# A change to a kernel

A Trainium2 kernel in raw Bass. Each change is traced through the code before it is run; then its result is given, and at the end why.

## The inputs

From the reference program:

~~~python
D_MODEL = 1024
BATCH = 1
SEQ = 1024
DEPTH = 2
DEC_BATCH = 1
DEC_SEQ = 64
PAST_LEN = 128
CHUNK = 64
PLE_DIM = 256
ALPHA = (2 * DEPTH) ** 0.25
BETA = (8 * DEPTH) ** -0.25
NORM_EPS = 1e-5
A_WIDTH = D_MODEL // 2
A_BLOCKS = 8
A_BLOCK_DIM = A_WIDTH // A_BLOCKS
A_CONV = 4
A_C = 8.0
B_HEADS = 4
B_HEAD_DIM = 128
B_WIDTH = B_HEADS * B_HEAD_DIM
B_CONV = 4
C_HEAD_DIM = 64
C_WIDTH = D_MODEL // 2
C_HEADS = C_WIDTH // C_HEAD_DIM
C_DECAY_LORA = 64
C_AAA_LORA = 64
C_GATE_LORA = 128
C_LNX_EPS = 64e-5
C_PROJ = 3 * C_WIDTH + C_DECAY_LORA + C_AAA_LORA + C_GATE_LORA
D_HEADS = 4
D_Q_LORA = 384
D_KV_LORA = 256
D_NOPE = 128
D_ROPE = 64
D_V = 128
D_WIDTH = D_HEADS * D_V
D_PROJ = D_Q_LORA + D_KV_LORA + D_ROPE
MLA_SCALE = (D_NOPE + D_ROPE) ** -0.5
ROPE_THETA = 10000.0
Q_BLOCK = 128
D_FF = 2816
FFN_CONV = 3
IN0 = 2 * A_WIDTH + 4 * B_WIDTH + 2 * B_HEADS
IN1 = C_PROJ + D_PROJ
kernel_name = 'hybrid_streaming_encoder_step'
~~~

The reference program's inputs, by name, type and shape:

~~~text
x_prompt: float32 [1, 1024, 1024]
x_sample: float32 [1, 64, 1024]
state_a_conv: float32 [1, 3, 512]
state_a_h: float32 [1, 512]
state_b_conv: float32 [1, 3, 1536]
state_b_s: float32 [1, 4, 128, 128]
state_c_shift: float32 [1, 1, 1792]
state_c_s: float32 [1, 8, 64, 64]
cache_d_ckv: float32 [1, 128, 256]
cache_d_krope: float32 [1, 128, 64]
state_ffn_conv: float32 [2, 1, 2, 5632]
p_prompt: float32 [2, 1, 1024, 256]
p_sample: float32 [2, 1, 64, 256]
w_in0: float32 [1024, 3080]
a_conv_w: float32 [4, 512]
a_conv_b: float32 [512]
a_w_r: float32 [8, 64, 64]
a_b_r: float32 [512]
a_w_i: float32 [8, 64, 64]
a_b_i: float32 [512]
a_lambda: float32 [512]
b_conv_w: float32 [4, 1536]
b_a_log: float32 [4]
b_dt_bias: float32 [4]
b_norm_g: float32 [128]
w_out0: float32 [1024, 1024]
w_in1: float32 [1024, 2496]
c_mu: float32 [1792]
c_w0: float32 [512]
c_w2: float32 [64, 512]
c_a0: float32 [512]
c_a2: float32 [64, 512]
c_g2: float32 [128, 512]
c_k_k: float32 [512]
c_k_a: float32 [512]
c_r_k: float32 [8, 64]
c_lnx_g: float32 [512]
c_lnx_b: float32 [512]
d_qa_g: float32 [384]
d_w_qb: float32 [384, 768]
d_kva_g: float32 [256]
d_w_kvb: float32 [256, 1024]
w_out1: float32 [1024, 1024]
ln_mix_g: float32 [2, 1024]
ln_mix_b: float32 [2, 1024]
ffn_w_up: float32 [2, 1024, 5632]
ffn_conv_w: float32 [2, 3, 5632]
ffn_conv_b: float32 [2, 5632]
ffn_w_down: float32 [2, 2816, 1024]
ln_ffn_g: float32 [2, 1024]
ln_ffn_b: float32 [2, 1024]
ple_w_gate: float32 [2, 1024, 1024]
ple_b_gate: float32 [2, 1024]
ple_w_proj: float32 [2, 256, 1024]
~~~

## The kernel

This version passes the check below. Parts that the changes do not touch are left out, as marked.

~~~python
def _np():
    import numpy as np
    return np
def column_plan():
    names = [("a_conv_w0", 4), ("a_conv_w1", 4), ("a_conv_w2", 4), ("a_conv_w3", 4)]
    plan, at = {}, 0
    for name, n in [("conv0_w0", 16), ("conv0_w1", 16), ("conv0_w2", 16), ("conv0_w3", 16), ("conv0_b", 16),
                    ("a_b_r", 4), ("a_b_i", 4), ("a_lambda", 4), ("b_norm_g", 1), ("c_mu", 14), ("c_w0", 4), ("c_a0", 4),
                    ("c_k_k", 4), ("c_k_a", 4), ("c_r_k", 4), ("c_lnx_g", 4), ("c_lnx_b", 4), ("d_qa_g", 3), ("d_kva_g", 2)]:
        plan[name] = at
        at += n
    for layer in range(2):
# ... lines 13 to 18 left out
    plan, at = {}, 0
# ... lines 20 to 27 left out
    plan, at = {}, 0
# ... lines 29 to 33 left out
def lay_out(inp):
# ... lines 35 to 74 left out
    w1 = a["w_in1"]
# ... lines 76 to 113 left out
    sp, nsmall = small_plan()
# ... lines 115 to 178 left out
    for at in (3, 0):
        out.append(rows(conv[:, 0:4], at, 3))
    for at in (1, 0):
        out.append(rows(h, at, 1)[0])
    for at in (3, 0):
# ... lines 184 to 186 left out
    for at in (1, 0):
# ... lines 188 to 193 left out
    for at in (2, 0):
        out.append(np.stack([rows(f[:, i * 44:(i + 1) * 44], at, 2) for i in range(2)]))
    return tuple(out)
def build(nc, io, NU):
# ... lines 198 to 206 left out
    sp_, NSMALL = small_plan()
# ... lines 208 to 212 left out
    with ctx:
# ... lines 214 to 221 left out
        SMALL = sb("SMALL", [128, NSMALL])
# ... lines 223 to 231 left out
        PS = ctx.enter_context(nc.psum_tensor("PS", [128, 8, 512], F32))
        def at(name, shape, offset, dt=F32):
            assert offset % 32 == 0
            n = 4
            for x in shape[1:]:
                n *= x
            assert offset + n <= SLAB, (name, offset + n, SLAB)
            return nc.alloc_sbuf_tensor_at(name, shape, dt, offset=base + offset)
# ... lines 240 to 294 left out
        def room(name, shape, dt=F32):
            t, n = at(name, shape, place[0], dt), 4
            for x in shape[1:]:
                n *= x
            place[0] += -(-n // 32) * 32
            return t
        def both(name, *shape):
            return [room("%s%d" % (name, p), [128, *shape]) for p in range(2)]
        LORA = room("LORA", [128, 2, 512])
        WG = room("WG", [128, 2, NT])
        RKV, PREP, BG, NORM = both("RKV", 3, NT), both("PREP", 4, NT), both("BG", 2, NT), both("NORM", NT)
# ... lines 306 to 323 stand in the diff
        place[0] = behind_states
        BGL, SQC, INC = both("BGL", 2, NT), both("SQC", NT), both("INC", NT)
        def small(name, n, first=0):
            return SMALL[:, sp_[name] + first:sp_[name] + first + n]
        IDENT, ONES, UPPER = small("identity", 128), small("ones", 128), small("upper", 128)
# ... lines 329 to 385 left out
        e_pe, e_act, e_dve, f_mean, f_var, f_act, f_dve = [sem(x) for x in (
            "e_pe", "e_act", "e_dve", "f_mean", "f_var", "f_act", "f_dve")]
        f_in = [sem("f_in0"), sem("f_in1")]
        c_ready, lora_in, c_state_in, c_state_set, c_state_out = [sem(x) for x in (
            "c_ready", "lora_in", "c_state_in", "c_state_set", "c_state_out")]
        c_in, c_pe, c_act, c_dve, c_pool = [[sem("%s%d" % (x, p)) for p in range(2)] for x in (
# ... lines 392 to 402 left out
            def at(self, i, name):
                return i * self.count + self.index[name] + 1
# ... lines 405 to 411 left out
        def level_mask(l):
            return small("level", 128, 128 * l)
        G_ACT = Stages("staged", "exps", "ko", "vb", *["w%d" % l for l in range(1, 7)], "v_new", "out")
        def heads_of(x):
            if x.shape[1] == 4:
                return x.unsqueeze(2).to_broadcast([128, 4, 128])
            return x.unsqueeze(1).to_broadcast([128, 4, 128])
        def per_head(bank):
            return PS[:, bank, :].rearrange("p (h n) -> p h n", h=4)
# ... lines 421 to 433 left out
                self.n, self.i = self.start + self.per * count, None
        def banks(slot, width=BW):
            return PS[:, 4 * slot:4 * slot + 4, 0:width]
# ... lines 437 to 444 stand in the diff
                self.count = len(names)
# ... lines 446 to 458 stand in the diff
        F_ACT = Stages("square", "ln", "inv", "affine", "hi")
        F_DVE = Stages("centred", "scaled", "plus", "gated", "lo")
        C_POOL = ChunkStages("a", "b", "v")
        C_SAMPLE = (0, 8)
        def is_sample(j):
            return isinstance(j[0], int) and j == C_SAMPLE
        def starts_set(j):
            return isinstance(j[0], int) and j == (0, 0)
        def is_first(j, p):
            return isinstance(j[0], int) and j == (0, 0) and p == 0
        def other(j, p):
            return (j[0], j[1] - 1) if p == 0 else j
        def chunk_columns(j, p):
            if is_sample(j):
# ... lines 473 to 492 left out
        def stacked(p, n, half):
            return PS[:, 4 * p + n, 256 * half:256 * half + 256].rearrange("p (m n) -> p m n", m=4)
        def pairs_of(x, n=64):
            return x.unsqueeze(1).to_broadcast([x.shape[0], 4, n])
        def half(h):
            return slice(64 * h, 64 * h + 64)
        PAIR_ID, PAIR_ONES = small("pair_identity", 64), small("pair_ones", 128)
# ... lines 500 to 528 left out
        def _(sp):
            sp.dma_start(COL[:, :], io["columns"]).then_inc(params_in, 16)
            sp.dma_start(SMALL[:, :], io["small"]).then_inc(params_in, 16)
            for k in range(8):
                sp.dma_start(X32[:, k, :], io["x"][:, k, :]).then_inc(x_in, 16)
            for s in range(2):
                sp.dma_start(RAW[:, s, :], io["units"][s]).then_inc(raw_in[s], 16)
            def load_units(first, last):
                with sp.Fori(first, last) as i:
                    for s in range(2):
                        sp.wait_ge(unit_split, 2 * i + s - 1)
                        sp.dma_start(RAW[:, s, :], io["units"][ds(2 * i + s, 1), :, :].rearrange("a p n -> p (a n)"))\
                          .then_inc(raw_in[s], 16)
            load_units(1, OUT_UNIT[1] // 2 + 2)
            sp.wait_ge(a_hi, 73)
            sp.dma_start(WG[:, :, :], CROW[12:14, :, :].rearrange("k p n -> p k n")).then_inc(e_wg, 16)
            sp.dma_start(LORA[:, :, :], io["w_lora"]).then_inc(lora_in, 16)
            def load_rows(m):
                sp.dma_start(RKV[m % 2][:, :, :], CROW[0:12, :, :].rearrange("(k m) p n -> m p k n", m=4)[m])\
# ... lines 548 to 550 left out
            for m in range(4):
                sp.wait_ge(e_dve, E_DVE.at(m, "bonus") - 1)
                sp.wait_ge(e_act, E_ACT.at(m, "g") - 1)
                sp.dma_start(PROW.rearrange("(k m) p n -> m p k n", m=4)[m], PREP[m % 2][:, :, :]).then_inc(e_out[m % 2], 16)
                sp.dma_start(BROW.rearrange("(k m) p n -> m p k n", m=4)[m], BG[m % 2][:, :, :]).then_inc(e_out[m % 2], 16)
                if m < 2:
                    load_rows(m + 2)
            for p in range(2):
                sp.wait_ge(e_out[p], 64)
            def load_tokens(p, columns):
                for first, rows_of in ((0, CROW[0:4]), (4, CROW[8:12]), (8, PROW)):
# ... lines 562 to 568 stand in the diff
                for p in range(2):
                    sp.wait_ge(c_pool[p], C_POOL.at((i, 0), "v"))
                    sp.wait_ge(c_dve[p], C_DVE.at((i, 0), "rs"))
                    load_tokens(p, chunk_columns((i, 1), p))
# ... lines 573 to 579 stand in the diff
                sp.dma_start(BGL[m % 2][:, :, :], BROW.rearrange("(k m) p n -> m p k n", m=4)[m]).then_inc(f_in[m % 2], 16)
            load_units(OUT_UNIT[1] // 2 + 2, NU // 2)
            sp.wait_ge(kept_ready, 1)
            sp.dma_start(io["kept"], KEPT[:, :]).then_inc(outs_done, 16)
            sp.wait_ge(outs_done, 16)
        @block.gpsimd
        def _(pool):
            ZERO = EPS[:, 3:4]
            def zeros(h):
                return EPS[half(h), 3:4].unsqueeze(2).to_broadcast([64, 4, 64])
            pool.wait_ge(eps_set, 4)
            def split_units(first, last):
                with pool.Fori(first, last) as i:
                    for s in range(2):
                        pool.wait_ge(raw_in[s], 16 * i + 16)
                        pool.wait_ge(unit_done, 2 * i + s + 1)
                        nc.gpsimd.tensor_tensor(WHI[:, s, :], RAW[:, s, :], ZERO.to_broadcast([128, 1024]), ALU.add)\
                            .then_inc(hi_split, 1)
                        pool.wait_ge(hi_split, 2 * i + s + 1)
                        nc.gpsimd.tensor_tensor(WLO[:, s, :], RAW[:, s, :], WHI[:, s, :], ALU.subtract)\
                          .then_inc(unit_split, 1)
            split_units(0, OUT_UNIT[1] // 2 + 1)
            def c_step(name, j, p):
                if name != "prep1":
                    return
                pool.wait_ge(c_dve[p], C_DVE.at(j, "as"))
                for h in range(2):
                    last = nc.gpsimd.tensor_tensor(A_B[p][half(h), :, half(h)], ARI[p][half(h), :, 0:64], zeros(h), ALU.add)
                last.then_inc(c_pool[p], 1)
                pool.wait_ge(c_dve[p], C_DVE.at(j, "bs"))
                for h in range(2):
                    last = nc.gpsimd.tensor_tensor(B_B[p][half(h), :, half(h)], B_S[p][half(h), :, :], zeros(h), ALU.add)
                last.then_inc(c_pool[p], 1)
                for h in range(2):
                    last = nc.gpsimd.tensor_tensor(V_B[p][half(h), :, half(h)], CIN[p][half(h), 4:8, :], zeros(h), ALU.add)
                last.then_inc(c_pool[p], 1)
            pool.wait_ge(c_ready, 1)
# ... lines 617 to 619 left out
        def _(pe):
# ... lines 621 to 662 left out
            def by_head(bank, lhs, rhs, start=True, stop=True):
                for h in range(4):
                    last = nc.tensor.matmul(PS[:, bank, 128 * h:128 * h + 128], lhs[:, h, :], rhs[:, h, :],
                                            start=start, stop=stop)
                return last
# ... lines 668 to 671 left out
            def prepare(i, p):
# ... lines 673 to 677 left out
                by_head(b + 1, KT[p], KT[p]).then_inc(s, 1)
                by_head(b + 2, KT[p], QT[p]).then_inc(s, 1)
# ... lines 680 to 682 left out
                pe.wait_ge(gdn_dve[p], G_DVE.at(i, "m0"))
                turned(b + 1, LM[p]).then_inc(s, 1)
            def level(l, i, p):
                s, b = gdn_pe[p], 4 * p
                pe.wait_ge(gdn_dve[p], G_DVE.at(i, "m%d" % l))
                by_head(b + 1, LM[p], TT[p]).then_inc(s, 1)
                pe.wait_ge(gdn_act[p], G_ACT.at(i, "w%d" % l))
                by_head(b + 2, TA[p], WW[p]).then_inc(s, 1)
                if l < 6:
                    by_head(b + 3, WW[p], TA[p]).then_inc(s, 1)
            def carry(i, p, before, state):
# ... lines 694 to 696 left out
                by_head(b, KT[p], state).then_inc(s, 1)
                pe.wait_ge(gdn_dve[p], G_DVE.at(i, "r"))
                by_head(b + 1, TT[p], RR[p]).then_inc(s, 1)
# ... lines 700 to 705 left out
                by_head(b + 3, KO[p], VN[p]).then_inc(s, 1)
# ... lines 707 to 881 left out
            def back(i, hh, n):
# ... lines 883 to 886 left out
                nc.tensor.transpose(PS[:, 7, 0:nq], OB[0:nq, g, :], IDENT[0:nq, 0:nq]).then_inc(a_back, 1)
# ... lines 888 to 899 left out
            def c_blocks(out, lhs, rhs, more=()):
                terms = [(lhs, rhs)] + list(more)
                for m in range(4):
                    for n, (l, r) in enumerate(terms):
                        last = nc.tensor.matmul(out[:, m, :], l[:, m, :], r if len(r.shape) == 2 else r[:, m, :],
                                                start=n == 0, stop=n == len(terms) - 1)
                return last
            def c_step(name, j, p):
# ... lines 908 to 922 stand in the diff
                    last.then_inc(s, 1)
# ... lines 924 to 964 stand in the diff
                                            start=True, stop=True)
                return last
            whole = slice(0, 128)
# ... lines 968 to 970 left out
            for m in range(4):
                if m:
                    pe.wait_ge(e_act, E_ACT.at(m - 1, "ln") - 1)
                e_product(m, 0, LORA[0:64, 0, 128 * m:128 * m + 128], WG[:, 0, :], half(0)).then_inc(e_pe, 1)
                if m:
                    pe.wait_ge(e_dve, E_DVE.at(m - 1, "bonus") - 1)
                e_product(m, 1, LORA[64:128, 0, 128 * m:128 * m + 128], WG[:, 0, :], half(1)).then_inc(e_pe, 1)
                pe.wait_ge(e_act, E_ACT.at(m, "w") - 1)
                e_product(m, 2, LORA[:, 1, 128 * m:128 * m + 128], WG[:, 1, :], whole).then_inc(e_pe, 1)
                pe.wait_ge(e_act, E_ACT.at(m, "square") - 1)
                e_product(m, 3, PAIR_ONES, NORM[m % 2], whole).then_inc(e_pe, 1)
                pe.wait_ge(e_dve, E_DVE.at(m, "rkk") - 1)
# ... lines 983 to 989 stand in the diff
                        pe.wait_ge(f_dve, F_DVE.at(m - 1, "centred") - 1)
                    for n in range(NB):
# ... lines 992 to 1003 left out
        def _(act):
# ... lines 1005 to 1050 left out
            act.dma_start(RGW[:, :, :, :], io["w_gates"]).then_inc(gates_in, 16)
# ... lines 1052 to 1094 left out
            act.dma_start(SS[:, :, :], io["s_b"]).then_inc(state_in, 16)
# ... lines 1096 to 1119 left out
            def level(l, i, p):
                act.wait_ge(gdn_pe[p], G_PE.at(i, "w%d" % l))
                nc.scalar.activation(WW[p][:, :, :], per_head(4 * p + 1), ACT.Copy).then_inc(gdn_act[p], 1)
            def carry(i, p, n=128):
# ... lines 1124 to 1126 left out
                nc.scalar.activation(VN[p][:, :, :], per_head(b + 1), ACT.Copy).then_inc(s, 1)
                act.wait_ge(gdn_pe[p], G_PE.at(i, "o"))
                nc.scalar.activation(OT[:, :, ds(t0, n)], per_head(b + 2)[:, :, 0:n], ACT.Copy).then_inc(s, 1)
# ... lines 1130 to 1142 left out
            act.dma_start(io["s_b_p"], SP[:, :, :]).then_inc(state_out, 16)
            act.wait_ge(gdn_dve[0], G_DVE.before(5))
            act.dma_start(io["s_b_s"], SS[:, :, :]).then_inc(state_out, 16)
# ... lines 1146 to 1148 left out
            act.dma_start(XR[:, :, :], io["x"]).then_inc(x_back, 16)
# ... lines 1150 to 1202 left out
            def layer_end(l):
# ... lines 1204 to 1211 left out
                act.dma_start(P32[:, :, :], io["p"][l]).then_inc(p_in, 16)
# ... lines 1213 to 1257 left out
            act.dma_start(ROPE[:, :, :], io["rope"]).then_inc(mla_in, 16)
            act.dma_start(CCK[:, :, :], io["cache_ckv"]).then_inc(cache_in, 16)
            act.dma_start(KRR[:, NT:NK], io["cache_krope"]).then_inc(kr_cache_in, 16)
# ... lines 1261 to 1276 left out
            act.dma_start(io["ckv"], CR[:, :, :]).then_inc(c_out, 16)
            act.wait_ge(kr_done, 1)
            act.dma_start(io["krope"], KRR[0:64, 0:NT]).then_inc(kr_out, 16)
# ... lines 1280 to 1339 left out
            def c_step(name, j, p):
                s = c_act[p]
                level = int(name[1:]) if name[0] in "wt" else 0
                if name == "prep0":
                    act.wait_ge(c_dve[p], C_DVE.at(j, "scan"))
                    nc.scalar.activation(PX[p][:, :, 1:65], CIN[p][:, 12:16, :], ACT.Exp, scale=-DECAY).then_inc(s, 1)
                    nc.scalar.activation(PI_S[p][:, :, :], CIN[p][:, 12:16, :], ACT.Exp, scale=DECAY).then_inc(s, 1)
                elif name == "prep2":
                    act.wait_ge(c_pe[p], C_PE.at(j, "bg"))
                    act.wait_ge(c_dve[p], C_DVE.at(j, "rb"))
                    for h in range(2):
                        last = nc.scalar.activation(BT_B[p][half(h), :, half(h)], per_head(4 * p + 3)[half(h), :, 64:128],
                                                    ACT.Copy, scale=-1.0)
                    last.then_inc(s, 1)
                    act.wait_ge(c_dve[p], C_DVE.at(j, "rk"))
                    for h in range(2):
                        last = nc.scalar.activation(
                            KT_B[p][half(h), :, half(h)].rearrange("p (b m) n -> p b m n", b=2),
                            k_group(p)[half(h), :, :].rearrange("p b (m n) -> p b m n", m=2)[:, :, :, 128:192], ACT.Copy)
# ... lines 1359 to 1395 stand in the diff
            nc.scalar.activation(WG[:, 1, :], WG[:, 1, :], ACT.Sigmoid).then_inc(wg_ready, 1)
            for m in range(4):
                p = m % 2
# ... lines 1399 to 1414 left out
            act.wait_ge(c_ready, 1)
# ... lines 1416 to 1426 left out
            for m in range(4):
                act.wait_ge(f_dve, F_DVE.at(m, "centred") - 1)
                nc.scalar.activation(SQC[m % 2][:, :], CO[:, m, :], ACT.Square).then_inc(f_act, 1)
# ... lines 1430 to 1437 stand in the diff
            act.wait_ge(gate_added, 20)
            act.dma_start(io["y"], Y[:, :, :]).then_inc(y_out, 16)
            act.wait_ge(y_out, 16)
            act.wait_ge(kr_out, 16)
        @block.vector
        def _(dve):
# ... lines 1444 to 1447 left out
            for k in range(8):
                dve.wait_ge(xh_ready, k + 1)
                nc.vector.tensor_tensor(XL[:, k, :], X32[:, k, :], XH[:, k, :], ALU.subtract).then_inc(xl_ready, 1)
            dve.wait_ge(params_in, 32)
            step(nc.vector.tensor_copy(WBAH[:, :], small("w_beta_alpha", 64)))
            nc.vector.tensor_tensor(WBAL[:, :], small("w_beta_alpha", 64), WBAH[:, :], ALU.subtract).then_inc(ba_split, 1)
            with dve.Fori(0, 8) as i:
                step.enter(i, 10)
                for s in range(2):
                    dve.wait_ge(slot_act, 2 * i + s + 7)
                    step(nc.vector.tensor_copy(U0[:, s, S0 - 3:S0],
                                               SMALL[:, ds(sp_["hist_conv0"] + 6 * i + 3 * s, 3)]))
# ... lines 1460 to 1466 left out
                    nc.vector.scalar_tensor_tensor(y, U0[:, s, 1:NT - 3], col_at("conv0_w0", 2 * i + s), y,
                                                   ALU.mult, ALU.add).then_inc(conv_done, 1)
# ... lines 1469 to 1487 left out
            for m in range(4):
# ... lines 1489 to 1508 left out
                nc.vector.tensor_tensor(XL[:, m, 4:NT], MIX[0][:, 4:NT], XH[:, m, 4:NT], ALU.subtract).then_inc(rg_vec, 1)
# ... lines 1510 to 1518 left out
            def prepare(i, p):
# ... lines 1520 to 1522 left out
                nc.vector.tensor_tensor(LM[p][:, :, :], heads_of(UPPER), heads_of(GB[:, ds(g0, 4)]), ALU.mult).then_inc(s, 1)
# ... lines 1524 to 1531 left out
                nc.vector.tensor_tensor(DB[p][:, :, :], per_head(b + 1), DB[p][:, :, :], ALU.mult).then_inc(s, 1)
                step(nc.vector.tensor_tensor(DA[p][:, :, :], DA[p][:, :, :], heads_of(UPPER), ALU.mult))
                dve.wait_ge(gdn_pe[p], G_PE.at(i, "qk"))
                nc.vector.tensor_tensor(DA[p][:, :, :], per_head(b + 2), DA[p][:, :, :], ALU.mult).then_inc(s, 1)
                nc.vector.tensor_tensor(QT[p][:, :, :], QT[p][:, :, :], EG[p][:, :, :], ALU.mult).then_inc(s, 1)
                dve.wait_ge(s, G_DVE.at(i, "lower"))
                nc.vector.tensor_tensor(LM[p][:, :, :], DB[p][:, :, :], heads_of(level_mask(0)), ALU.mult).then_inc(s, 1)
                dve.wait_ge(s, G_DVE.at(i, "m0"))
                nc.vector.tensor_tensor(TA[p][:, :, :], heads_of(IDENT), LM[p][:, :, :], ALU.subtract)
                dve.wait_ge(gdn_pe[p], G_PE.at(i, "m_turned"))
                nc.vector.tensor_tensor(TT[p][:, :, :], heads_of(IDENT), per_head(b + 1), ALU.subtract).then_inc(s, 1)
                dve.wait_ge(s, G_DVE.at(i, "t0"))
                nc.vector.tensor_tensor(LM[p][:, :, :], DB[p][:, :, :], heads_of(level_mask(1)), ALU.mult).then_inc(s, 1)
            def level(l, i, p):
                s, b = gdn_dve[p], 4 * p
                dve.wait_ge(gdn_pe[p], G_PE.at(i, "tt%d" % l))
                nc.vector.tensor_tensor(TT[p][:, :, :], TT[p][:, :, :], per_head(b + 2), ALU.subtract).then_inc(s, 1)
                if l < 6:
                    dve.wait_ge(gdn_pe[p], G_PE.at(i, "ta%d" % l))
                    nc.vector.tensor_tensor(TA[p][:, :, :], TA[p][:, :, :], per_head(b + 3), ALU.subtract).then_inc(s, 1)
                    nc.vector.tensor_tensor(LM[p][:, :, :], DB[p][:, :, :], heads_of(level_mask(l + 1)), ALU.mult)\
                      .then_inc(s, 1)
            def carry(i, p, state):
# ... lines 1555 to 1559 left out
                nc.vector.tensor_tensor(RR[p][:, :, :], RR[p][:, :, :], VB[p][:, :, :], ALU.add).then_inc(s, 1)
# ... lines 1561 to 1564 left out
                nc.vector.tensor_tensor(state[:, :, :], state[:, :, :], per_head(b + 3), ALU.add).then_inc(s, 1)
# ... lines 1566 to 1588 left out
            def o_lo(h):
                dve.wait_ge(xh_ready, 12 + h + 1)
                nc.vector.tensor_tensor(XL[:, 4 + h, :], OT[:, h, :], XH[:, 4 + h, :], ALU.subtract).then_inc(mix_ready[0], 1)
# ... lines 1592 to 1601 left out
            def norm(n):
                dve.wait_ge(ln_mean, 1 + n)
                for k in range(8):
                    nc.vector.scalar_tensor_tensor(rows(Y[:, k, :]), banks(0), -1 / 1024, rows(Y[:, k, :]),
                                                   ALU.mult, ALU.add).then_inc(ln_sub, 1)
# ... lines 1607 to 1658 left out
            def layer_end(l):
# ... lines 1660 to 1666 left out
                with dve.Fori(0, 4) as i:
                    for s in range(2):
                        dve.wait_ge(unit_done, 2 * i + s + first + 3)
                        nc.vector.scalar_tensor_tensor(
                            rows(Y[:, ds(2 * i + s, 1), :].rearrange("p a n -> p (a n)")),
                            rows(XR[:, ds(2 * i + s, 1), :].rearrange("p a n -> p (a n)")), ALPHA, banks(s),
                            ALU.mult, ALU.add).then_inc(out_read, 1)
# ... lines 1674 to 1692 left out
                for j in range(2):
                    nc.vector.tensor_tensor(PL[:, j, :], P32[:, j, :], PH[:, j, :], ALU.subtract).then_inc(p_split, 1)
                norm(2 * l + 1)
                with dve.Fori(0, 4) as i:
                    step.enter(i, 2)
                    for s in range(2):
# ... lines 1699 to 1704 left out
                        nc.vector.tensor_tensor(y, y, SG[s][:, :], ALU.add).then_inc(gate_added, 1)
                step.leave(4)
            layer_end(0)
            for k in range(8):
                dve.wait_ge(x_hi, k + 1)
                nc.vector.tensor_tensor(XL[:, k, :], Y[:, k, :], XH[:, k, :], ALU.subtract).then_inc(x_lo, 1)
            gaps(x_lo, 8, in_ready)
            dve.wait_ge(x_out, 16)
            with dve.Fori(0, 7) as i:
                step.enter(i, 10)
                for s in range(2):
# ... lines 1716 to 1722 left out
                    nc.vector.scalar_tensor_tensor(DX[:, s, 4:NT], DX[:, s, 4:NT], col_at("c_mu", 2 * i + s), U1[:, s, 4:NT],
                                                   ALU.mult, ALU.add).then_inc(shifted, 1)
# ... lines 1725 to 1733 left out
            nc.vector.tensor_tensor(CL[:, :, NT:NK], CCK[:, :, :], CH[:, :, NT:NK], ALU.subtract).then_inc(m_lo, 1)
            for j in range(5):
# ... lines 1736 to 1738 left out
                nc.vector.tensor_tensor(l, x, h, ALU.subtract).then_inc(m_lo, 1)
            def rotate(out, x, slot, tmp, done):
                step(nc.vector.tensor_tensor(rows(tmp), banks(slot), rows(ROPE[:, 1, :]), ALU.mult))
                step(nc.vector.tensor_tensor(out, x, ROPE[:, 0, :], ALU.mult))
                nc.vector.tensor_tensor(out, out, tmp, ALU.add).then_inc(done, 1)
# ... lines 1744 to 1774 left out
            def low_out(i, hh, n):
# ... lines 1776 to 1779 left out
                nc.vector.tensor_tensor(XL[:, m, t0:t0 + own].rearrange("p a n -> p (a n)"), PS[:, 7, 0:own],
                                        XH[:, m, t0:t0 + own].rearrange("p a n -> p (a n)"), ALU.subtract).then_inc(a_hi, 1)
            order = [(hh, n) for hh in range(2) for n in range(STEPS)]
            with dve.Fori(0, 2) as i:
                step.enter(i, 2 * 9 * 2)
                top(i, 0, 0)
                for x, (hh, n) in enumerate(order):
                    if x + 1 < len(order):
                        top(i, *order[x + 1])
                    keys2(i, hh, n)
# ... lines 1790 to 1800 stand in the diff
                r, k, kk, kka = [CIN[p][:, n:n + 4, :] for n in (0, 8, 16, 20)]
                if name == "prep0":
                    dve.wait_ge(c_in[p], 48 * j[0] + 48 + 48 * j[1])
                    decay = CIN[p][:, 12:16, :].rearrange("p m n -> p (m n)")
                    nc.vector.tensor_tensor_scan(decay, RUN[:, :], decay, 0.0, ALU.mult, ALU.add).then_inc(s, 1)
                elif name == "prep1":
                    dve.wait_ge(c_act[p], C_ACT.at(j, "pi"))
                    nc.vector.tensor_tensor(ARI[p][:, :, 0:64], kk, PX[p][:, :, 0:64], ALU.mult).then_inc(s, 1)
                    nc.vector.tensor_tensor(B_S[p][:, :, :], kka, PI_S[p][:, :, :], ALU.mult).then_inc(s, 1)
                    for h in range(2):
                        last = nc.vector.tensor_tensor(K_B[p][half(h), :, half(h)], k[half(h), :, :],
                                                       PI_S[p][half(h), :, :], ALU.mult)
                    last.then_inc(s, 1)
                    nc.vector.tensor_tensor(ARI[p][:, :, 64:128], r, PX[p][:, :, 1:65], ALU.mult).then_inc(s, 1)
                elif name == "prep2":
                    dve.wait_ge(c_pe[p], C_PE.at(j, "l"))
                    level_blocks(0, p).then_inc(s, 1)
                    dve.wait_ge(s, C_DVE.at(j, "lm0"))
                    nc.vector.tensor_tensor(TA_B[p][:, :, :], heads_of(IDENT), LM_B[p][:, :, :], ALU.subtract).then_inc(s, 1)
                    dve.wait_ge(c_pe[p], C_PE.at(j, "bg"))
                    upper = small("pair_upper", 64)
                    nc.vector.scalar_tensor_tensor(RB_S[p][:, :, :], per_head(4 * p + 3)[:, :, 0:64], -1.0, pairs_of(upper),
                                                   ALU.mult, ALU.mult).then_inc(s, 1)
                    for h in range(2):
                        strict = small("pair_strict", 64)[half(h), :].unsqueeze(1).unsqueeze(1).to_broadcast([64, 2, 2, 64])
                        last = nc.vector.tensor_tensor(
                            AK_B[p][half(h), :, half(h)].rearrange("p (b m) n -> p b m n", b=2),
                            k_group(p)[half(h), :, :].rearrange("p b (m n) -> p b m n", m=2)[:, :, :, 0:64], strict, ALU.mult)
                    last.then_inc(s, 1)
                    nc.vector.tensor_tensor(
                        RK_S[p][:, :, :].rearrange("p (b m) n -> p b m n", b=2),
                        k_group(p).rearrange("p b (m n) -> p b m n", m=2)[:, :, :, 64:128],
# ... lines 1833 to 1867 stand in the diff
                p = m % 2
                r, k, v = [RKV[p][:, n, :] for n in range(3)]
                kk, k2, kka, x = PREP[p][:, KKR, :], PREP[p][:, K2R, :], PREP[p][:, KKAR, :], NORM[p][:, :]
# ... lines 1871 to 1875 left out
                nc.vector.scalar_tensor_tensor(k2, kka, -1.0, k, ALU.add, ALU.mult).then_inc(e_dve, 1)
                dve.wait_ge(e_dve, E_DVE.at(m, "k2a") - 1)
                nc.vector.scalar_tensor_tensor(k2, k2, col("c_k_a", m), k, ALU.mult, ALU.add).then_inc(e_dve, 1)
# ... lines 1879 to 1883 left out
                dve.wait_ge(e_pe, E_PE.at(m, "bonus") - 1)
                nc.vector.tensor_tensor(rows(BG[p][:, BONUSR, :]), banks((5 * m + 4) % 2), rows(v), ALU.mult).then_inc(e_dve, 1)
            for p in range(2):
# ... lines 1887 to 1893 stand in the diff
                nc.vector.memset(PX[p][:, :, 0:1], 1.0)
                nc.vector.tensor_copy(ARI[p][:, :, 128:192], pairs_of(PAIR_ID))
            nc.vector.memset(CO[:, :, 0:S0], 0.0)
            nc.vector.memset(CO[:, :, S0 + 64:P0], 0.0)
            nc.vector.engine_nop().then_inc(c_ready, 1)
            dve.wait_ge(c_ready, 1)
            run_chunks(dve, c_step)
            for m in range(4):
                o = CO[:, m, :]
                dve.wait_ge(f_mean, m + 1)
                nc.vector.scalar_tensor_tensor(rows(o), banks(0), -1 / 64, rows(o), ALU.mult, ALU.add).then_inc(f_dve, 1)
# ... lines 1905 to 1908 left out
                nc.vector.tensor_tensor(o, o, BGL[m % 2][:, BONUSR, :], ALU.add).then_inc(f_dve, 1)
# ... lines 1910 to 1912 left out
                nc.vector.tensor_tensor(XL[:, m, :], o, XH[:, m, :], ALU.subtract).then_inc(f_dve, 1)
# ... lines 1914 to 1917 left out
def kernel(**inputs):
# ... lines 1919 to 1923 left out
    arrays, io = {}, {}
    for name, v in lay_out(inputs).items():
        arrays["in_" + name] = v
        io[name] = nc.dram_tensor("in_" + name, v.shape, mybir.dt.float32, kind="ExternalInput").ap()
    for name, shape in outputs().items():
        io[name] = nc.dram_tensor("out_" + name, shape, mybir.dt.float32, kind="ExternalOutput").ap()
# ... lines 1930 to 1932 left out
~~~

## The check

Each version is built for the chip and then run in the instruction-level simulator with its race detector on. The run must end, and the outputs must be finite and agree with the reference within bounds. A version can fail by a data race, a semaphore race, a deadlock, NaN or inf, wrong values, a read of memory that it has not written, or a refusal by the build. The simulator fills memory that was never written with NaN and refuses most reads of bytes that still belong to an earlier tile.

## Change 1, to the kernel above

~~~diff
--- before.py
+++ after.py
@@ -306,18 +306,16 @@
         K2R, SIGR, KKR, KKAR, BONUSR, GR = 0, 1, 2, 3, 0, 1
         place[0] = AR
         RUN = room("RUN", [128, 256])
-        MS = [room("MS%d" % n, [128, 4, 64]) for n in range(2)]
-        MB = room("MB", [128, 4, 128])
+        MB = [room("MB%d" % n, [128, 4, 128]) for n in range(2)]
         behind_states = place[0]
         CIN = both("CIN", 24, 64)
-        A_B, B_B, K_B, V_B, LM_B, W_B, TA_B, AK_B, BT_B, KT_B, VT_B = [both(x, 4, 128) for x in (
-            "A_B", "B_B", "K_B", "V_B", "LM_B", "W_B", "TA_B", "AK_B", "BT_B", "KT_B", "VT_B")]
+        A_B, B_B, K_B, V_B, LM_B, W_B, TA_B, TT_B, AK_B, BT_B, KT_B, VT_B = [both(x, 4, 128) for x in (
+            "A_B", "B_B", "K_B", "V_B", "LM_B", "W_B", "TA_B", "TT_B", "AK_B", "BT_B", "KT_B", "VT_B")]
         ARI = both("ARI", 4, 192)
-        B_S, PI_S, TT_S, W_S, RB_S, RK_S, V_S = [both(x, 4, 64) for x in (
-            "B_S", "PI_S", "TT_S", "W_S", "RB_S", "RK_S", "V_S")]
+        B_S, PI_S, RB_S, RK_S = [both(x, 4, 64) for x in ("B_S", "PI_S", "RB_S", "RK_S")]
         PX = both("PX", 4, 65)
-        TT_B, U_B, X_S, U_S = V_B, K_B, W_S, B_S
-        ZEROED = [x[p] for x in (A_B, B_B, K_B, V_B, LM_B, W_B, AK_B, BT_B, KT_B, VT_B) for p in range(2)] + [MB]
+        U_B, X_B = K_B, W_B
+        ZEROED = [x[p] for x in (A_B, B_B, K_B, V_B, AK_B, BT_B, KT_B) for p in range(2)] + MB
         TAIL = SLAB // 32 * 32
         CO = at("CO", [128, 4, NT], TAIL - 4 * TILE)
         assert place[0] <= TAIL - 4 * TILE, (place[0], TAIL - 4 * TILE)
@@ -437,8 +435,8 @@
         def rows(x, width=BW):
             return x.rearrange("p (b n) -> p b n", n=width)
         C_LEVELS = range(1, 6)
-        FIRST = ["prep0", "prep1", "prep2", "prep3", "w1", "t1", "w2", "t2", "w3"]
-        SECOND = ["t3", "w4", "t4", "w5", "t5", "carry1", "carry2", "carry3", "carry4"]
+        FIRST = ["prep0", "prep1", "prep2", "prep3", "w1", "t1", "w2", "t2"]
+        SECOND = ["w3", "t3", "w4", "t4", "w5", "t5", "carry1", "carry2", "carry3"]
         class ChunkStages:
             def __init__(self, *names):
                 self.index = {n: k + 1 for k, n in enumerate(names)}
@@ -446,13 +444,12 @@
             def at(self, j, name):
                 return j[0] * self.count + (self.index[name] + self.count * j[1])
         C_PE = ChunkStages("l", "kg", "bg", "mt", "vt",
-                           *[x + str(l) for l in C_LEVELS for x in (("lw", "ta", "tt") if l < 5 else ("lw", "tt"))],
-                           "x", "u", "m", "o")
-        C_ACT = ChunkStages("px", "pi", "bt", "kt", "vs", "vt",
-                            *[x + str(l) for l in C_LEVELS for x in ("ws", "wb")[:2 - (l == 5)]], "x", "u", "o", "mb")
+                           *[x + str(l) for l in C_LEVELS for x in (("lw", "tt", "ta") if l < 5 else ("lw", "tt"))],
+                           "x", "u", "o", "m")
+        C_ACT = ChunkStages("px", "pi", "bt", "kt", "vt", *["w%d" % l for l in C_LEVELS], "x", "u", "o")
         C_DVE = ChunkStages("scan", "as", "bs", "kb", "rs", "lm0", "ta0", "rb", "ak", "rk", "tt0", "lm1",
-                            *[x for l in C_LEVELS for x in ["tt%d" % l] + (["ta%d" % l, "lm%d" % (l + 1)] if l < 5 else [])],
-                            "u", "m0", "m")
+                            *[x for l in C_LEVELS for x in (["lm%d" % (l + 1), "tt%d" % l, "ta%d" % l] if l < 5 else ["tt5"])],
+                            "m0", "m")
         E_PE = Stages("w", "a", "g", "norm", "bonus")
         E_ACT = Stages("w", "a", "g", "square", "ln", "inv")
         E_DVE = Stages("kk0", "k2a", "k2", "kk", "b", "rkk", "bonus")
@@ -562,7 +559,9 @@
                     n = rows_of.shape[0]
                     sp.dma_start(CIN[p][:, first:first + n, :], rows_of[:, :, columns].rearrange("a p n -> p a n"))\
                       .then_inc(c_in[p], 16)
-            sp.dma_start(MS[1][:, :, :], io["s_c"]).then_inc(c_state_in, 16)
+            sp.wait_ge(c_ready, 1)
+            for h in range(2):
+                sp.dma_start(MB[1][half(h), :, half(h)], io["s_c"][half(h)]).then_inc(c_state_in, 16)
             for p in range(2):
                 load_tokens(p, chunk_columns((0, 0), p))
             with sp.Fori(0, 7) as i:
@@ -573,7 +572,7 @@
             sp.wait_ge(c_pool[0], C_POOL.at((0, 7), "v"))
             sp.wait_ge(c_dve[0], C_DVE.at((0, 7), "rs"))
             load_tokens(0, chunk_columns(C_SAMPLE, 0))
-            sp.wait_ge(c_act[0], C_ACT.at(C_SAMPLE, "mb"))
+            sp.wait_ge(c_act[0], C_ACT.at(C_SAMPLE, "o"))
             for m in range(4):
                 if m >= 2:
                     sp.wait_ge(f_dve, F_DVE.at(m - 2, "gated") - 1)
@@ -908,15 +907,13 @@
                 b, s = 4 * p, c_pe[p]
                 level = int(name[1:]) if name[0] in "wt" else 0
                 if name == "prep2":
-                    pe.wait_ge(c_pool[p], C_POOL.at(j, "a"))
-                    pe.wait_ge(c_dve[p], C_DVE.at(j, "bs"))
-                    c_blocks(stacked(p, 0, 0), A_B[p], B_S[p]).then_inc(s, 1)
+                    pe.wait_ge(c_pool[p], C_POOL.at(j, "b"))
+                    c_blocks(per_head(b), A_B[p], B_B[p]).then_inc(s, 1)
                     pe.wait_ge(c_dve[p], C_DVE.at(j, "rs"))
                     for m in range(4):
                         last = nc.tensor.matmul(k_group(p)[:, m // 2, 192 * (m % 2):192 * (m % 2) + 192], K_B[p][:, m, :],
                                                 ARI[p][:, m, :], start=True, stop=True)
                     last.then_inc(s, 1)
-                    pe.wait_ge(c_pool[p], C_POOL.at(j, "b"))
                     for m in range(4):
                         last = nc.tensor.matmul(per_head(b + 3)[:, m, :], B_B[p][:, m, :], ARI[p][:, m, 64:192],
                                                 start=True, stop=True)
@@ -924,41 +921,35 @@
                 elif name == "prep3":
                     pe.wait_ge(c_act[p], C_ACT.at(j, "kt"))
                     pe.wait_ge(c_dve[p], C_DVE.at(j, "rk"))
-                    c_blocks(stacked(p, 1, 0), LM_B[p], PAIR_ID).then_inc(s, 1)
+                    c_blocks(per_head(b + 1), LM_B[p], IDENT).then_inc(s, 1)
                     pe.wait_ge(c_pool[p], C_POOL.at(j, "v"))
-                    c_blocks(stacked(p, 2, 0), V_B[p], PAIR_ID).then_inc(s, 1)
+                    c_blocks(per_head(b + 2), V_B[p], IDENT).then_inc(s, 1)
                 elif name[0] == "w":
-                    pe.wait_ge(c_dve[p], C_DVE.at(j, "lm%d" % level))
-                    c_blocks(stacked(p, 1, 0), LM_B[p], TT_S[p]).then_inc(s, 1)
+                    pe.wait_ge(c_dve[p], C_DVE.at(j, "tt%d" % (level - 1) if level > 1 else "lm1"))
+                    c_blocks(per_head(b + 1), LM_B[p], TT_B[p]).then_inc(s, 1)
                 elif name[0] == "t":
+                    if level == 1:
+                        pe.wait_ge(c_act[p], C_ACT.at(j, "vt"))
+                    pe.wait_ge(c_dve[p], C_DVE.at(j, "ta%d" % (level - 1)))
+                    pe.wait_ge(c_act[p], C_ACT.at(j, "w%d" % level))
+                    c_blocks(per_head(b + 2), TA_B[p], W_B[p]).then_inc(s, 1)
                     if level < 5:
-                        pe.wait_ge(c_act[p], C_ACT.at(j, "wb%d" % level))
-                        by_head(b + 3, W_B[p], TA_B[p]).then_inc(s, 1)
-                    else:
-                        pe.wait_ge(c_act[p], C_ACT.at(j, "ws5"))
-                    c_blocks(stacked(p, 2, 0), TA_B[p], W_S[p]).then_inc(s, 1)
+                        c_blocks(per_head(b + 3), W_B[p], TA_B[p]).then_inc(s, 1)
                 elif name == "carry1":
-                    state = MS[is_sample(j)]
                     if is_sample(j):
-                        pe.wait_ge(c_state_in, 16)
+                        pe.wait_ge(c_state_in, 32)
                     elif not is_first(j, p):
                         pe.wait_ge(c_dve[1 - p], C_DVE.at(other(j, p), "m"))
-                    pe.wait_ge(c_act[p], C_ACT.at(j, "vt"))
-                    c_blocks(stacked(p, 1, 0), A_B[p], state, [(AK_B[p], V_S[p])]).then_inc(s, 1)
+                    c_blocks(per_head(b + 1), A_B[p], MB[is_sample(j)], [(AK_B[p], VT_B[p])]).then_inc(s, 1)
                 elif name == "carry2":
                     pe.wait_ge(c_act[p], C_ACT.at(j, "x"))
                     pe.wait_ge(c_dve[p], C_DVE.at(j, "tt5"))
-                    c_blocks(stacked(p, 2, 0), TT_B[p], X_S[p]).then_inc(s, 1)
+                    c_blocks(per_head(b + 2), TT_B[p], X_B[p]).then_inc(s, 1)
                 elif name == "carry3":
                     pe.wait_ge(c_act[p], C_ACT.at(j, "u"))
-                    c_blocks(stacked(p, 3, 0), BT_B[p], U_S[p], [(KT_B[p], V_S[p])]).then_inc(s, 1)
-                    if is_sample(j):
-                        pe.wait_ge(c_state_set, 1)
-                    elif not is_first(j, p):
-                        pe.wait_ge(c_act[1 - p], C_ACT.at(other(j, p), "mb"))
-                    pe.wait_ge(c_dve[p], C_DVE.at(j, "u"))
-                    c_blocks(stacked(p, 1, 0), MB, ARI[p][:, :, 64:128], [(U_B[p], RB_S[p]), (VT_B[p], RK_S[p])])\
+                    c_blocks(stacked(p, 1, 0), MB[is_sample(j)], ARI[p][:, :, 64:128], [(U_B[p], RB_S[p]), (VT_B[p], RK_S[p])])\
                         .then_inc(s, 1)
+                    c_blocks(per_head(b + 3), BT_B[p], U_B[p], [(KT_B[p], VT_B[p])]).then_inc(s, 1)
             def e_product(m, use, lhs, rhs, partitions):
                 for n in range(NB):
                     last = nc.tensor.matmul(PS[:, 4 * ((5 * m + use) % 2) + n, 0:BW], lhs, rhs[partitions, n * BW:(n + 1) * BW],
@@ -983,7 +974,7 @@
                 e_product(m, 4, PAIR_ONES, NORM[m % 2], whole).then_inc(e_pe, 1)
             pe.wait_ge(e_dve, E_DVE.at(3, "bonus") - 1)
             run_chunks(pe, c_step)
-            pe.wait_ge(c_act[0], C_ACT.at(C_SAMPLE, "mb"))
+            pe.wait_ge(c_act[0], C_ACT.at(C_SAMPLE, "o"))
             for m in range(5):
                 if m < 4:
                     if m:
@@ -1359,37 +1350,19 @@
                     last.then_inc(s, 1)
                 elif name == "prep3":
                     act.wait_ge(c_pe[p], C_PE.at(j, "vt"))
-                    nc.scalar.activation(V_S[p][:, :, :], stacked(p, 2, 0), ACT.Copy).then_inc(s, 1)
-                    for h in range(2):
-                        last = nc.scalar.activation(VT_B[p][half(h), :, half(h)], stacked(p, 2, 0)[half(h), :, :], ACT.Copy)
-                    last.then_inc(s, 1)
+                    nc.scalar.activation(VT_B[p][:, :, :], per_head(4 * p + 2), ACT.Copy).then_inc(s, 1)
                 elif name[0] == "w":
                     act.wait_ge(c_pe[p], C_PE.at(j, "lw%d" % level))
-                    nc.scalar.activation(W_S[p][:, :, :], stacked(p, 1, 0), ACT.Copy).then_inc(s, 1)
-                    if level < 5:
-                        for h in range(2):
-                            last = nc.scalar.activation(W_B[p][half(h), :, half(h)], stacked(p, 1, 0)[half(h), :, :], ACT.Copy)
-                        last.then_inc(s, 1)
+                    nc.scalar.activation(W_B[p][:, :, :], per_head(4 * p + 1), ACT.Copy).then_inc(s, 1)
                 elif name == "carry1":
                     act.wait_ge(c_pe[p], C_PE.at(j, "x"))
-                    nc.scalar.activation(X_S[p][:, :, :], stacked(p, 1, 0), ACT.Copy).then_inc(s, 1)
+                    nc.scalar.activation(X_B[p][:, :, :], per_head(4 * p + 1), ACT.Copy).then_inc(s, 1)
                 elif name == "carry2":
                     act.wait_ge(c_pe[p], C_PE.at(j, "u"))
-                    nc.scalar.activation(U_S[p][:, :, :], stacked(p, 2, 0), ACT.Copy).then_inc(s, 1)
+                    nc.scalar.activation(U_B[p][:, :, :], per_head(4 * p + 2), ACT.Copy).then_inc(s, 1)
                 elif name == "carry3":
-                    if is_sample(j):
-                        act.wait_ge(c_state_in, 16)
-                        act.wait_ge(c_pe[1], C_PE.at((0, 7), "o"))
-                        for h in range(2):
-                            last = nc.scalar.activation(MB[half(h), :, half(h)], MS[1][half(h), :, :], ACT.Copy)
-                        last.then_inc(c_state_set, 1)
                     act.wait_ge(c_pe[p], C_PE.at(j, "o"))
                     nc.scalar.activation(CO[:, :, chunk_columns(j, p)], stacked(p, 1, 0), ACT.Copy).then_inc(s, 1)
-                elif name == "carry4":
-                    act.wait_ge(c_dve[p], C_DVE.at(j, "m"))
-                    for h in range(2):
-                        last = nc.scalar.activation(MB[half(h), :, half(h)], MS[is_sample(j)][half(h), :, :], ACT.Copy)
-                    last.then_inc(s, 1)
             act.wait_ge(a_hi, 73)
             act.wait_ge(e_wg, 16)
             nc.scalar.activation(WG[0:64, 0, :], WG[0:64, 0, :], ACT.Tanh).then_inc(wg_ready, 1)
@@ -1430,8 +1403,9 @@
                 f_ln(m)
             for n, (out, p, j) in enumerate((("s_c_p", 1, (0, 7)), ("s_c_s", 0, C_SAMPLE))):
                 act.wait_ge(c_dve[p], C_DVE.at(j, "m"))
-                act.dma_start(io[out], MS[n][:, :, :]).then_inc(c_state_out, 16)
-            act.wait_ge(c_state_out, 32)
+                for h in range(2):
+                    act.dma_start(io[out][half(h)], MB[n][half(h), :, half(h)]).then_inc(c_state_out, 16)
+            act.wait_ge(c_state_out, 64)
             act.wait_ge(f_dve, F_DVE.at(3, "lo") - 1)
             act.dma_start(XR[:, :, :], XROW).then_inc(x_back, 16)
             layer_end(1)
@@ -1790,11 +1764,7 @@
                     low_out(i, hh, n)
             step.leave(2)
             def level_blocks(l, p):
-                for h in range(2):
-                    mask = SMALL[half(h), sp_["level"] + 128 * l + 64 * h:sp_["level"] + 128 * l + 64 * h + 64]
-                    last = nc.vector.tensor_tensor(LM_B[p][half(h), :, half(h)], stacked(p, 0, 0)[half(h), :, :],
-                                                   pairs_of(mask), ALU.mult)
-                return last
+                return nc.vector.tensor_tensor(LM_B[p][:, :, :], per_head(4 * p), heads_of(level_mask(l)), ALU.mult)
             def c_step(name, j, p):
                 s = c_dve[p]
                 level = int(name[1:]) if name[0] in "wt" else 0
@@ -1833,35 +1803,26 @@
                         upper.unsqueeze(1).unsqueeze(1).to_broadcast([128, 2, 2, 64]), ALU.mult).then_inc(s, 1)
                 elif name == "prep3":
                     dve.wait_ge(c_pe[p], C_PE.at(j, "mt"))
-                    nc.vector.tensor_tensor(TT_S[p][:, :, :], pairs_of(PAIR_ID), stacked(p, 1, 0), ALU.subtract).then_inc(s, 1)
+                    nc.vector.tensor_tensor(TT_B[p][:, :, :], heads_of(IDENT), per_head(4 * p + 1), ALU.subtract).then_inc(s, 1)
                     dve.wait_ge(s, C_DVE.at(j, "ta0"))
                     level_blocks(1, p).then_inc(s, 1)
-                elif name == "t5":
-                    dve.wait_ge(c_pe[p], C_PE.at(j, "tt5"))
-                    for h in range(2):
-                        last = nc.vector.tensor_tensor(TT_B[p][half(h), :, half(h)], TT_S[p][half(h), :, :],
-                                                       stacked(p, 2, 0)[half(h), :, :], ALU.subtract)
-                    last.then_inc(s, 1)
+                elif name[0] == "w":
+                    if level < 5:
+                        dve.wait_ge(c_pe[p], C_PE.at(j, "lw%d" % level))
+                        level_blocks(level + 1, p).then_inc(s, 1)
                 elif name[0] == "t":
                     dve.wait_ge(c_pe[p], C_PE.at(j, "tt%d" % level))
-                    nc.vector.tensor_tensor(TT_S[p][:, :, :], TT_S[p][:, :, :], stacked(p, 2, 0), ALU.subtract).then_inc(s, 1)
-                    nc.vector.tensor_tensor(TA_B[p][:, :, :], TA_B[p][:, :, :], per_head(4 * p + 3), ALU.subtract).then_inc(s, 1)
-                    level_blocks(level + 1, p).then_inc(s, 1)
-                elif name == "carry2":
-                    dve.wait_ge(c_act[p], C_ACT.at(j, "u"))
-                    for h in range(2):
-                        last = nc.vector.tensor_copy(U_B[p][half(h), :, half(h)], U_S[p][half(h), :, :])
-                    last.then_inc(s, 1)
+                    nc.vector.tensor_tensor(TT_B[p][:, :, :], TT_B[p][:, :, :], per_head(4 * p + 2), ALU.subtract).then_inc(s, 1)
+                    if level < 5:
+                        dve.wait_ge(c_pe[p], C_PE.at(j, "ta%d" % level))
+                        nc.vector.tensor_tensor(TA_B[p][:, :, :], TA_B[p][:, :, :], per_head(4 * p + 3), ALU.subtract)\
+                            .then_inc(s, 1)
                 elif name == "carry3":
-                    state = MS[is_sample(j)]
-                    if is_sample(j):
-                        dve.wait_ge(c_state_set, 1)
+                    state = MB[is_sample(j)]
                     dve.wait_ge(c_pe[p], C_PE.at(j, "m"))
-                    if not is_first(j, p):
-                        dve.wait_ge(c_act[1 - p], C_ACT.at(other(j, p), "mb"))
-                    nc.vector.tensor_tensor(state[:, :, :], state[:, :, :], stacked(p, 3, 0), ALU.add).then_inc(s, 1)
+                    nc.vector.tensor_tensor(state[:, :, :], state[:, :, :], per_head(4 * p + 3), ALU.add).then_inc(s, 1)
                     dve.wait_ge(s, C_DVE.at(j, "m0"))
-                    nc.vector.tensor_tensor(state[:, :, :], state[:, :, :], PX[p][:, :, 64:65].to_broadcast([128, 4, 64]),
+                    nc.vector.tensor_tensor(state[:, :, :], state[:, :, :], PX[p][:, :, 64:65].to_broadcast([128, 4, 128]),
                                             ALU.mult).then_inc(s, 1)
             dve.wait_ge(a_hi, 73)
             for m in range(4):
@@ -1887,7 +1848,6 @@
                 dve.wait_ge(e_out[p], 64)
             for x in ZEROED:
                 nc.vector.memset(x[:, :, :], 0.0)
-            step(nc.vector.memset(MS[0][:, :, :], 0.0))
             step(nc.vector.memset(RUN[:, :], 1.0))
             nc.vector.memset(RUN[:, :].rearrange("p (c t) -> p c t", t=64)[:, :, 0:1], 0.0)
             for p in range(2):
~~~

### Trace

1. The diff, in order.
 - Layout: `MS` goes and `MB` becomes two full tiles. `TT_B` becomes its own buffer, `TT_S, W_S, V_S` go, and `U_B, X_B = K_B, W_B`. `ZEROED` loses LM_B, W_B and VT_B.
 - Stage lists: `w3` moves to SECOND and `carry4` goes. C_PE, C_ACT and C_DVE are renamed and reordered.
 - SP: waits `c_ready`, then loads s_c into MB[1] with two DMAs. The BGL load waits `"o"` instead of `"mb"`.
 - PE: prep2 to carry3 write full banks b to b+3. After `run_chunks` the wait is `"o"` instead of `"mb"`.
 - ACT: one full copy per stage, `carry4` dropped, four state-out DMAs.
 - DVE: full-tile masks, `lm` moved into the w stages, state update on MB; the MS memset goes.

2. Space. RUN, MB0 and MB1 take 1024 + 2·2048 bytes, against 1024 + 2·1024 + 2048 before, so `behind_states` stays put. After it, three pairs of 1024-byte tiles go (6144 bytes) and one pair of 2048 comes (4096). The total shrinks.

3. Do unzeroed buffers get read before a write? LM_B is fully written by `level_blocks`: `per_head(4 * p)` and `heads_of(level_mask(l))` are both [128,4,128]. W_B, VT_B and TT_B are each written over all 128 columns before PE reads them. TA_B is fully written from IDENT and LM_B. Bank b is filled by four 128-column products. Every byte has a writer under its new name.

4. Does U_B on K_B spoil K_B's zero off-diagonal blocks? DVE writes only `K_B[p][half(h), :, half(h)]`, while ACT now writes all of U_B. A_B, B_B, AK_B and VT_B are block diagonal, as are IDENT - LM^T and MB, so X and U have zero off-diagonal blocks. K_B keeps its zeros. In time, ACT's write follows `"u"` on PE, later than `kg`; the next `kb` follows DVE's wait on PE `"m"`. Closed.

5. Counts. DVE emits lm0, ta0, rb, ak, rk, tt0, lm1, then lm2, tt1, ta1, up to lm5, tt4, ta4, tt5, m0, m: the C_DVE order. PE emits lw, tt, ta per level, then x, u, o, m. ACT emits px, pi, bt, kt, vt, w1 to w5, x, u, o. All agree.

6. Levels by hand. w1 waits lm1, which is after tt0. t1 waits ACT vt (bank b+2 read) and w1. prep3 already waited kt and rk, so bank b+3's bt and rb reads are over. w2 waits tt1, which follows lm2. t2 waits ta1, after DVE has read b+2 and b+3. t5 waits ta4. DVE overwrites LM_B for level 2 only after lw1. Closed for level 1, a middle level and the last.

7. Carry. x overwrites b+1 after t5's wait on w5. u overwrites b+2 after tt5. o overwrites b+1 after ACT x. m overwrites b+3 after ta4, which the tt5 wait covers. DVE changes MB only after PE `"m"`, so both PE reads of MB are over. The next chunk's carry1 waits `C_DVE.at(other(j, p), "m")`.

8. Next chunk in the same slot: can PE rewrite b+1 before ACT has read o, or b+3 before DVE m0? prep2 waits pool `"b"` and DVE `"rs"`. DVE reaches `as` after its own m0 and m, and after ACT pi, which follows the earlier o on the same queue. Inside the chunk loop the reuse is ordered.

9. Sample state. The MB[1] memset precedes `c_ready`, SP waits for it, and each DMA moves a [64,4,64] half. `c_state_in` reaches 32 only when both have landed in full. DVE's update gets this through PE `"m"`. SP's earlier waits do not need `c_ready`, so no cycle appears. The outgoing DMAs wait m and total 64.

10. The interleaving of FIRST (8 names) with SECOND (9) is in lines left out; nothing is concluded from it.

11. The BGL load now starts at sample `"o"`. It begins at `behind_states`, where CIN takes 12288 bytes, then A_B and B_B take 4096 each, and K_B starts at 20480. PE `"m"` may still be reading U_B[0] there. BGL ends at 16·NT bytes; NT's definition is left out, so the exact end cannot be formed. With 1024 + 64 tokens and a few gap columns it would be about 17.5 KB, below 20480. SQC writes wait on `f_dve`, behind DVE's m. No fault is shown here.

12. PE's wait after `run_chunks`. Before, `"mb"` came from ACT carry4, which waited DVE `"m"`; passing it meant DVE had finished reading bank b+3. Now `pe.wait_ge(c_act[0], C_ACT.at(C_SAMPLE, "o"))` means only that ACT has read bank 1. Is bank 3 still in use? The sample runs in slot 0, b = 0. PE issues `o`, then `c_blocks(per_head(b + 3), BT_B[p], U_B[p], ...)` into bank 3, and DVE then runs `state + per_head(4 * p + 3)` as m0, reading bank 3.

13. What does PE write next? For m = 0 the loop skips `if m:` and enters `for n in range(NB)`. The product's own line is left out, but DVE consumes it after `f_mean` as `banks(0)`, which is `PS[:, 0:4, 0:BW]`, against `rows(o)` of the same shape. The mean therefore fills banks 0, 1, 2 and 3, and its n = 3 part lands in bank 3.

14. Does anything order that write behind m0? ACT `"o"` depends on PE `"o"`, issued before PE `"m"`, and on nothing of DVE's m0. PE's own matmul order only puts the mean after the m product. DVE's `f_mean` wait orders DVE after PE, the wrong direction. The `f_dve` wait applies only from m = 1. The Trainium skill's PSUM page says hardware does not arbitrate a TensorE write and a VectorE read of one bank and quadrant, and that even disjoint columns collide. Here the bytes overlap too: columns 0 to BW of bank 3 against 0 to 512. On the printed waits, the write is unordered with the read.

15. Weighing. Levels, carries, aliases and counts close. The fault met is at the hand-over from the chunks to the group norm: replacing `"mb"` by `"o"` dropped the only printed path from DVE's m0 read of bank 3 to PE's first mean product. It needs no particular loop trip and should be reported as a data race in PSUM, ahead of any wrong state value. The residual doubt is the left-out body of the mean loop.

Verdict before the run: it fails with a data race (chance of passing: 13 in 100).

### Result

The version failed with a data race.

~~~text
PsumBankConflict: PSUM bank conflict (core 0): DVE READ(PS) and the earlier PE WRITE(PS) both use PSUM bank 3, partitions 0-31, and nothing orders them: the earlier instruction is PE instruction #16470 and engine DVE is only synchronized with PE instructions through #16466.
Prior Instruction I-5643 :  PE Matmult out=[dt.float32@PS_set+1536:[[4096, 128], [1, 274]]] in=[dt.float32@CO_192_set+822:[[4384, 128], [1, 274]], dt.float32@SMALL_set+256:[[2106, 128], [1, 128]]] start_tensor_calc=True stop_tensor_calc=True tile_size=(128, 128) tile_position=(0, 0)  update:S[f_mean]++1
Current Instruction I-12111 : DVE TensorTensor wait:S[c_pe0]>=207 out=[dt.float32@MB1_153_set:[[512, 128], [1, 512]]] in=[dt.float32@MB1_153_set:[[512, 128], [1, 512]], dt.float32@PS_set+1536:[[4096, 128], [1, 512]]] op=AluOpType.add  update:S[c_dve0]++1
~~~

## Trying a fix

Steps 12 to 14 found it: PE's `PS_set+1536` write is bank 3 of the first mean, and DVE's wait `S[c_pe0]>=207` (23·9) marks the sample's m0. PE needs DVE's `"m"` beside ACT's `"o"`, which still guards bank 1 and `CO`.

~~~diff
--- before.py
+++ after.py
@@ -976,4 +976,5 @@
             run_chunks(pe, c_step)
             pe.wait_ge(c_act[0], C_ACT.at(C_SAMPLE, "o"))
+            pe.wait_ge(c_dve[0], C_DVE.at(C_SAMPLE, "m"))
             for m in range(5):
                 if m < 4:
~~~

DVE's `"m"` follows m0, so bank 3 is read before the first mean overwrites it. PE has already issued the product that DVE awaits, so no cycle arises, and no count or space changes. The message's widths give NT = 4384/4 = 1096; BGL ends at 17536, short of `U_B[0]` at 20480, so SP's `"o"` wait can stay. A fault hidden in left-out lines is the remaining risk. Chance of passing: 88 in 100.

The patched version passed the check.

The run confirms that the added wait closes the race on bank 3 and that no further fault shows; the patched version was not run on a chip. The patch cures the fault. It waits for `"m"`, one stage later than the bank's last read at `"m0"`, so the first mean also waits for the sample's final decay multiply, as it did through `"mb"` before the change. PE's wait is the place to mend, and nothing of the change is given up.

## Why change 1 failed

The deciding rule rests on the Trainium skill's PSUM page: a TensorE write and a VectorE read of one bank and quadrant at the same time are not arbitrated and raise an error, and here, as the message says, nothing orders the two. Before the change PE waited for `"mb"`, which ACT issued after `carry4` had waited for `C_DVE.at(j, "m")`, so the wait covered DVE's read through ACT. A chip would be exposed too, when the two meet or when the mean overwrites the state product first; no chip run was made.

The trace in hindsight. The verdict was right; steps 12 to 14 decided it, and they hold. Step 1's summary is too broad, since `o` still writes only the 256 columns of `stacked(p, 1, 0)`, `kg` still writes products of 192 columns, two to a bank, and ACT's `prep2` still copies by halves. The recounts agree: 1024 + 2·2048 equals 1024 + 2·1024 + 2048, both 5120; three pairs of 1024 give 6144 against 4096; `K_B` starts at 12288 + 4096 + 4096 = 20480. Step 13 inferred the product from `banks(0)`, its own line being left out; the message's PE write of 274 columns at `PS_set+1536` bears it out. Step 11 assumed the column count; the message's 4384 = 4 · 1096 bears out 16 · 1096 = 17536. Step 8 rests on the left-out chunk interleaving, as step 10 partly admits; the patched version's pass shows no race there in the simulator.

To carry over. When a stage is removed and a wait is renamed to an earlier stage, list every engine, PSUM bank and buffer that the old wait covered through its chain. Check that the first later use of each bank by another engine, and the first later conflicting use of each buffer, is still ordered after the last use that the old wait covered.
